# A change to a kernel

A Trainium2 kernel in Tile. Each change is traced through the code before it is run; then its result is given, and at the end why.

## The inputs

From the reference program:

~~~python
D_MODEL = 1024
BATCH = 1
SEQ = 128
DEPTH = 1
DEC_BATCH = 1
DEC_SEQ = 512
PAST_LEN = 128
GRID_W = 64
N_HEADS = 8
N_KV_HEADS = 2
HEAD_DIM = 128
KV_REP = N_HEADS // N_KV_HEADS
ATTN_W = N_HEADS * HEAD_DIM
KV_W = N_KV_HEADS * HEAD_DIM
ROPE_THETA = 10000.0
Q_BLOCK = 128
CONV_W = D_MODEL
CONV_K = 3
D_INNER = 2 * D_MODEL
SSD_HEADDIM = 64
N_SSD_HEADS = D_INNER // SSD_HEADDIM
N_SSD_GROUPS = 8
SSD_HPG = N_SSD_HEADS // N_SSD_GROUPS
D_STATE = 128
SSD_CONV_DIM = D_INNER + 2 * N_SSD_GROUPS * D_STATE
CHUNK = 128
D_FF = -(-8 * D_MODEL // 768) * 256
N_BRANCH = 3
IN_SIZES = (ATTN_W, KV_W, KV_W, CONV_W, CONV_W, CONV_W, D_INNER, SSD_CONV_DIM, 2 * N_SSD_HEADS, N_BRANCH * D_MODEL)
IN_DIM = sum(IN_SIZES)
EPS = 1e-6
kernel_name = 'hybrid_gated_attn_conv_ssd_diffusion_step'
_drawn_inputs = setup_inputs
def setup_inputs(seed: int = 0) -> dict:
    key = jax.random.key(seed)
    ks = iter(jax.random.split(key, 40))
    f32 = jnp.float32
    def nrm(shape, scale):
        return jax.random.normal(next(ks), shape, f32) * scale
    dt0 = jnp.exp(jax.random.uniform(next(ks), (DEPTH, 2, N_SSD_HEADS), f32, np.log(1e-3), np.log(1e-1)))
    return {
        'x_prompt': nrm((BATCH, SEQ, D_MODEL), 1.0),
        'x_sample': nrm((DEC_BATCH, DEC_SEQ, D_MODEL), 1.0),
        'c': nrm((DEC_BATCH, D_MODEL), 1.0),
        'cache_k': nrm((DEC_BATCH, DEPTH, PAST_LEN, N_KV_HEADS, HEAD_DIM), 1.0),
        'cache_v': nrm((DEC_BATCH, DEPTH, PAST_LEN, N_KV_HEADS, HEAD_DIM), 1.0),
        'state_ssd': nrm((DEC_BATCH, DEPTH, 2, N_SSD_HEADS, SSD_HEADDIM, D_STATE), 0.1),
        'c_ctx': nrm((D_MODEL,), 1.0),
        'ada_w': nrm((DEPTH, D_MODEL, 6 * D_MODEL), 0.5 * D_MODEL ** -0.5),
        'ada_b': nrm((DEPTH, 6 * D_MODEL), 0.02),
        'norm1_g': 1.0 + nrm((DEPTH, D_MODEL), 0.02),
        'norm2_g': 1.0 + nrm((DEPTH, D_MODEL), 0.02),
        'w_in': nrm((DEPTH, D_MODEL, IN_DIM), D_MODEL ** -0.5),
        'q_norm_g': 1.0 + nrm((DEPTH, HEAD_DIM), 0.02),
        'k_norm_g': 1.0 + nrm((DEPTH, HEAD_DIM), 0.02),
        'w_attn_o': nrm((DEPTH, ATTN_W, D_MODEL), ATTN_W ** -0.5),
        'conv_w': nrm((DEPTH, CONV_K, CONV_W), CONV_K ** -0.5),
        'w_conv_o': nrm((DEPTH, CONV_W, D_MODEL), CONV_W ** -0.5),
        'ssd_conv_w': nrm((DEPTH, CONV_K, SSD_CONV_DIM), CONV_K ** -0.5),
        'ssd_conv_b': nrm((DEPTH, SSD_CONV_DIM), 0.02),
        'ssd_dt_bias': dt0 + jnp.log(-jnp.expm1(-dt0)),
        'ssd_a_log': jnp.log(jax.random.uniform(next(ks), (DEPTH, 2, N_SSD_HEADS), f32, 1.0, 16.0)),
        'ssd_d': 1.0 + nrm((DEPTH, N_SSD_HEADS), 0.1),
        'ssd_norm_g': 1.0 + nrm((DEPTH, D_INNER), 0.02),
        'w_ssd_o': nrm((DEPTH, D_INNER, D_MODEL), D_INNER ** -0.5),
        'w_merge': nrm((DEPTH, D_MODEL, D_MODEL), D_MODEL ** -0.5),
        'ffn_w1': nrm((DEPTH, D_MODEL, 2 * D_FF), D_MODEL ** -0.5),
        'ffn_w2': nrm((DEPTH, D_FF, D_MODEL), D_FF ** -0.5),
    }
def setup_inputs(seed=0):
    import zlib
    import numpy as np
    out = dict(_drawn_inputs(seed))
    spreads = {}
    factors = {'cache_k': 8.0,
     'cache_v': 8.0,
     'state_ssd': 3.678,
     'norm2_g': 8.0,
     'q_norm_g': 8.0,
     'k_norm_g': 8.123,
     'ssd_d': 8.0,
     'ssd_norm_g': 21.422}
    for name, (base, spread) in spreads.items():
        noise = np.random.default_rng([zlib.crc32(name.encode()), seed]).standard_normal(out[name].shape)
        drawn = base * np.exp(spread * noise) if base else spread * noise
        out[name] = __import__('jax').numpy.asarray(drawn.astype(out[name].dtype))
    for name, factor in factors.items():
        out[name] = (out[name] * factor).astype(out[name].dtype)
    return out
~~~

## The kernel

This version passes the check below. Parts that the changes do not touch are left out, as marked.

~~~python
from contextlib import ExitStack, contextmanager
import numpy as np
import concourse.bass as bass
import concourse.tile as tile
from concourse import mybir
from concourse._compat import with_exitstack
F32 = mybir.dt.float32
F32R = mybir.dt.float32r
AF = mybir.ActivationFunctionType
ALU = mybir.AluOpType
AX = mybir.AxisListType
P = 128
D = 1024
KB = D // P
NLAT = 512
NCTX = 128
T = NLAT + NCTX
NT = T // P
HT = T // 2
# ... lines 20 to 24 left out
HP = 64
NS = 128
GW = HPG * HP
DFF = 2816
EPS = 1e-6
SCALE = HD ** -0.5
# ... lines 31 to 37 stand in the diff
C_SIN = C_COS + 4 * P
C_END = C_SIN + 4 * P
def f32(t):
    return t.bitcast(F32)
class Op:
    def __init__(self, hi, lo):
        self.hi, self.lo = hi, lo
    def __getitem__(self, i):
        return Op(self.hi[i], self.lo[i])
class Weights:
    def __init__(self, tiles):
# ... lines 49 to 54 stand in the diff
        self.tile = pool.tile
@with_exitstack
def layer_kernel(
    ctx: ExitStack,
    tc: tile.TileContext,
    consts, xF, cF, crows, cols, ada1, ada2, rows, w_dt, w_k, w_v, w_q, w_cv, w_x, w_bc, w_z,
    w_gt, w_ao, w_co, w_so, w_mg, w_f1, w_f2, cacheKT, cacheV, state,
    outF, new_k, new_v, new_s,
):
    nc = tc.nc
    pe, act, dve, pool = nc.tensor, nc.scalar, nc.vector, nc.gpsimd
    mult, add, sub = ALU.mult, ALU.add, ALU.subtract
    uid = [0]
    def nm(s):
        uid[0] += 1
        return f"{s}_{uid[0]}"
    const = ctx.enter_context(tc.tile_pool(name="const", bufs=1))
    hpool = ctx.enter_context(tc.tile_pool(name="hpool", bufs=2 * KB))
    wp = ctx.enter_context(tc.tile_pool(name="wp", bufs=2))
    fs = ctx.enter_context(tc.tile_pool(name="fs", bufs=8))
    dr = ctx.enter_context(tc.tile_pool(name="dr", bufs=1, space=bass.MemoryType.DRAM))
    def slot(p=None, tag="s", dt=F32, bufs=None):
        kw = {} if bufs is None else {"bufs": bufs}
        return (p or fs).tile([P, T], dt, tag=tag, name=nm(tag), **kw)
# ... lines 79 to 86 left out
    pv_ = {}
    for k, n in (("ab", 48), ("n1", 8), ("n2", 8), ("xcw", 96), ("xcb", 32), ("cw", 24), ("sg", 16)):
        pv_[k] = par[:, o:o + n]
        o += n
    rws = const.tile([P, rows.shape[0]], F32, name="rws")
    gq, gk = rws[:, 0:128], rws[:, 128:256]
# ... lines 93 to 97 left out
    A1 = const.tile([P, KB, 2], F32, name="A1")
    A2 = const.tile([P, KB, 2], F32, name="A2")
    ssq = const.tile([P, NT, NG], F32, name="ssq")
    D_o = dr.tile([NHEAD, P, T], F32, name="D_o")
    D_c = dr.tile([KB, P, T], F32, name="D_c")
# ... lines 103 to 108 stand in the diff
    def mx():
        return psums[-1].tile([P, 512], F32, tag="mx", name=nm("mx"), bufs=8 - 2 * psums[-1].n_acc)
    @contextmanager
    def psum(n_acc):
        with tc.tile_pool(name=nm("psum"), bufs=2, space=bass.MemoryType.PSUM) as p:
            psums.append(PsumPool(p, n_acc))
            yield
            psums.pop()
    def split(hi_t, lo_t, src, scale=None):
        if scale is None:
            act.copy(hi_t, src)
            dve.tensor_tensor(lo_t, src, f32(hi_t), op=sub)
        else:
            act.mul(hi_t, src, scale)
            dve.scalar_tensor_tensor(lo_t, src, scale, f32(hi_t), op0=mult, op1=sub)
        return Op(hi_t, lo_t)
    def wtiles(shape):
        out = []
        for tag in ("wh", "wl"):
# ... lines 128 to 130 left out
            out.append(t[:, :n].rearrange(f"p ({names}) -> p {names}", **dict(zip("abc", shape))))
        return Op(*out)
    def wraw(src, a, b, n=256):
        t = wp.tile([P, 4, 256], F32, tag="wr", name=nm("wr"), bufs=3)
        nc.sync.dma_start(t[:, :b - a, :n], src[:, a:b])
        return t[:, :b - a, :n]
    def wload(src, k=KB, n=256, urgent=True):
        out = []
        for a in range(0, k, 4):
            b = min(a + 4, k)
            raw, w = wraw(src, a, b, n), wtiles((b - a, n))
            with ExitStack() as pr:
                if urgent:
                    pr.enter_context(tc.high_priority())
                split(w.hi, w.lo, raw)
            out.append(w)
        return Weights(out)
    def qraw(src, a):
        t = wp.tile([P, 2, 4, P], F32, tag="wr", name=nm("wr"), bufs=3)
        nc.sync.dma_start(t, src[:, a])
        return t
    def qload(src):
        out = []
        for a in range(2):
            raw, w = qraw(src, a), wtiles((2, 4, P))
# ... lines 156 to 162 stand in the diff
        w = [wtiles((2, 4, P)) for _ in range(4)]
        with tc.high_priority():
            pool.tensor_tensor(s31[:, 1], r0[:, 1], r1[:, 1], op=add)
            pool.tensor_tensor(s31[:, 0], r0[:, 0], r0[:, 1], op=add)
            pool.tensor_tensor(s24[:, 0], s31[:, 1], r0[:, 0], op=add)
            pool.tensor_tensor(s24[:, 1], s24[:, 0], r1[:, 0], op=add)
            split(w[0].hi[:, 0], w[0].lo[:, 0], r0[:, 0])
            split(w[0].hi[:, 1], w[0].lo[:, 1], s24[:, 0])
            split(w[1].hi, w[1].lo, s31)
            split(w[2].hi, w[2].lo, r1)
            split(w[3].hi[:, 0], w[3].lo[:, 0], s24[:, 1])
        return w
    def sunit(src, forms, uv):
        w = sload(src)
        a, b, c, d = (mx()[:, :HT] for _ in range(4))
        u, v = uv[:, 0], uv[:, 1]
        def product(out, q, form, more=False):
            for i in range(KB // 2):
                l, x = w[q // 2][:, q % 2, i], forms[form][i]
                for j, (y, z) in enumerate(((l.hi, x.hi), (l.hi, x.lo), (l.lo, x.hi))):
                    pe.matmul(out, y, z, start=not more and i == 0 and j == 0, stop=i == KB // 2 - 1 and j == 2,
                              skip_group_check=True)
        def first(f, *args, **kw):
            with tc.high_priority():
                f(*args, **kw)
        def quarters(g):
            product(a, 0, "B11")
            first(act.copy, u, a)
            product(b, 1, "T2")
            first(dve.tensor_tensor, u, u, b, op=sub)
            product(c, 2, "T3")
            first(dve.tensor_tensor, v, c, u, op=sub)
            product(d, 3, "T1")
            first(dve.tensor_tensor, g[:, 3], v, d, op=sub)
            product(a, 4, "B21", True)
            product(c, 5, "T4", True)
            first(dve.tensor_tensor, g[:, 2], c, u, op=sub)
            product(d, 6, "B22", True)
# ... lines 201 to 206 stand in the diff
        pe.matmul(out, l.lo, r.hi, start=False, stop=stop)
    def bank(ps, e):
        return ps[e][:, :HT] if isinstance(ps, tuple) else ps[:, e, :HT]
    def fblock(ps, w, m, b, k, halves=(0, 1), first=True, last=True, start=0):
        for i in range(start, k):
            l = w[:, i, m * P:(m + 1) * P]
            for j, (x, y) in enumerate(((l.hi, b[i].hi), (l.hi, b[i].lo), (l.lo, b[i].hi))):
                for e in halves:
                    pe.matmul(bank(ps, e), x, y[:, e * HT:(e + 1) * HT], start=first and i == 0 and j == 0,
                              stop=last and i == k - 1 and j == 2)
    def fparts(ps, w, m):
        fblock(ps, w, m, h, KB // 2, last=False)
        yield
        fblock(ps, w, m, h, KB, first=False, start=KB // 2)
    def flat(ps):
        return ps.rearrange("p a b -> p (a b)")[:, :T]
    def hv(ps):
        return ps[:, :, :HT]
    def v2(t):
        return t.rearrange("p (a b) -> p a b", a=2)
    def tblock(out, b, blk, w, n=256):
        for i in range(KB):
            mm3(out, b[i][:, blk * P:(blk + 1) * P], w[:, i, :n], i == 0, i == KB - 1)
    def rms_scale(dst, src, n, tmp_pool):
        t = tmp_pool.tile(list(src.shape), F32, tag="rms", name=nm("rms"))
        dve.tensor_scalar(t, src, 1.0 / n, EPS, op0=mult, op1=add)
        pool.tensor_tensor(dst, t, half[:src.shape[0], :src.shape[1]], op=ALU.pow)
    def rowcast(rs, parts, tmp):
        pr = acc()
        lo, hi = parts[0][0], parts[-1][0] + parts[-1][1]
# ... lines 237 to 253 left out
    with tc.tile_pool(name="start", bufs=10) as sp, psum(2):
# ... lines 255 to 267 left out
        act.activation(th, cf, AF.Tanh, scale=0.5)
# ... lines 269 to 281 left out
        def modulation_split(k):
# ... lines 283 to 285 left out
            for i in range(0, KB, 4):
                split(ah[:, i:i + 4], al[:, i:i + 4], aw[:, i:i + 4])
            aws[k] = Op(ah, al)
        def modulation(k):
            pm, w = mx(), aws.pop(k)
            n = 4 if k in ADA_SPLIT else 2
            for i in range(KB):
                if k in ADA_SPLIT:
                    pe.matmul(pm[:n, :256], cr4[:, i, :], w.hi[:, i, :], start=i == 0, stop=False)
                    pe.matmul(pm[:n, :256], cr4[:, i, :], w.lo[:, i, :], start=False, stop=i == KB - 1)
# ... lines 296 to 298 left out
            act.copy(rows1[k][:n, :], pm[:n, :256])
        def modulated(k):
            pt = mx()
# ... lines 302 to 304 left out
            dve.tensor_tensor(mod1[:, k], pt[:, :4].rearrange("p (e s) -> p e s", s=2),
                              pv_["ab"][:, k:16:8].unsqueeze(2).to_broadcast([P, 2, 2]), op=add)
            dve.tensor_scalar(A1[:, k], mod1[:, k, 1], 1.0, pv_["n1"][:, k:k + 1], op0=add, op1=mult)
            hk = slot(sp, "sq", bufs=3)
            for s, (a, n) in enumerate(SEGS):
# ... lines 310 to 315 stand in the diff
            if k + 1 < KB and k + 1 not in aws:
                modulation_load(k + 1)
            if k + 1 in ADA_SPLIT:
                modulation_split(k + 1)
            if k == 1:
# ... lines 321 to 329 left out
    nlc = const.tile([P, NT, W64], F32, name="nlc")
    eas = const.tile([P, NT, W64], F32, name="eas")
    dte = const.tile([P, NT, W64], F32, name="dte")
    cd = const.tile([P, NT, W64], F32, name="cd")
    cw2 = const.tile([P, 128], F32, name="cw2")
    dve.tensor_scalar(cw2[:, :96], pv_["xcw"], 0.5, None, op0=mult)
    dve.tensor_scalar(cw2[:, 96:], pv_["xcb"], 0.5, None, op0=mult)
    def decays():
        N = NT * W64
        c3 = lambda x: x.rearrange("p (c n) -> p c n", n=W64)
        w = wload(w_dt, n=W64)
        ps = acc()
        for i in range(KB):
            l = w[:, i, :W64]
            for j, (x, y) in enumerate(((l.hi, h[i].hi), (l.hi, h[i].lo), (l.lo, h[i].hi))):
# ... lines 345 to 375 left out
        yield
        pa = mx()
        dirs = lambda x, d: x.rearrange("p (c g d r) -> p c g d r", d=2, g=NG, c=NT)[:, :, :, d, :]
        for d, tri in ((0, tri_f), (1, tri_b)):
            for c in range(NT):
                pe.matmul(dirs(pa[:, :N], d)[:, c], tri, dirs(v, d)[:, c], start=True, stop=True)
        dve.tensor_copy(acs, pa[:, :N])
        pt = mx()
        pe.matmul(pt[:, :N], ones, v, start=True, stop=True)
        dve.tensor_copy(tot, pt[:, :N])
        yield
# ... lines 387 to 389 left out
        dve.tensor_tensor(tot, tot, acs, op=sub)
# ... lines 391 to 394 left out
        dve.tensor_tensor(flat2(nlc), q, acs, op=sub)
        at = acc()
        for t in range(NT):
            pe.transpose(flat(at)[:W64, t * P:(t + 1) * P], acs[:, t * W64:(t + 1) * W64], ident)
        asb = slot()
# ... lines 400 to 438 stand in the diff
            dve.scalar_tensor_tensor(t[:, a + 1:a + n], x[:, a:a + n - 1], w0, t[:, a + 1:a + n], op0=mult, op1=add)
            dve.scalar_tensor_tensor(t[:, a:a + n - 1], x[:, a + 1:a + n], w2, t[:, a:a + n - 1], op0=mult, op1=add)
# ... lines 441 to 452 stand in the diff
        nc.sync.dma_start(cs, consts[:, C_COS:])
        cos = lambda t: cs[:, t * P:(t + 1) * P]
        sin = lambda t: cs[:, (4 + t) * P:(5 + t) * P]
        NKT = T + P
        kT = [Op(ap.tile([P, NKT], F32R, name=nm("kh"), bufs=1), ap.tile([P, NKT], F32R, name=nm("kl"), bufs=1))
              for _ in range(NKV)]
        vv = Op(ap.tile([P, 6, 256], F32R, name="vh", bufs=1), ap.tile([P, 6, 256], F32R, name="vl", bufs=1))
        def heads_norm_rope(w, g, store=None, out=None, eager=False):
            raw = ap.tile([P, NT, 256], F32, tag="raw", name=nm("raw"))
            out.append(raw)
            s = ap.tile([P, 2 * NT], F32, tag="ss", name=nm("ss"))
            r = ap.tile([P, 2 * NT], F32, tag="rr", name=nm("rr"))
            def norm(ts):
                c = slice(2 * ts[0], 2 * ts[-1] + 2)
                rms_scale(r[:, c], s[:, c], HD, ap)
                for t in ts:
                    for j in range(2):
                        x = raw[:, t, j * P:(j + 1) * P]
                        dve.scalar_tensor_tensor(x, x, r[:, 2 * t + j:2 * t + j + 1], g, op0=mult, op1=mult)
                if store is not None and ts[-1] == NT - 1:
                    nc.sync.dma_start(store, raw[:, NT - 1, :])
                for t in ts:
                    if t < 4:
                        rope(t)
            def rope(t):
                x = raw[:, t, :].rearrange("p (h d) -> p h d", h=2)
                y = ap.tile([P, 2, P], F32, tag="tmp", name=nm("rot"), bufs=3)
                xv = x.rearrange("p h (i two) -> p h i two", two=2)
                yv = y.rearrange("p h (i two) -> p h i two", two=2)
                sv = sin(t).rearrange("p (i two) -> p i two", two=2)
                for e in range(2):
                    dve.tensor_tensor(yv[:, :, :, e], xv[:, :, :, 1 - e],
                                      sv[:, :, e].unsqueeze(1).to_broadcast([P, 2, 64]), op=mult)
                dve.tensor_tensor(x, x, cos(t).unsqueeze(1).to_broadcast([P, 2, P]), op=mult)
                dve.tensor_tensor(x, x, y, op=add)
            for t in range(NT):
                pq = mx()
                tblock(pq[:, :256], h, t, w)
                sq = ap.tile([P, 256], F32, tag="tmp", name=nm("sq"), bufs=3)
                act.copy(raw[:, t, :], pq[:, :256])
                for j in range(2):
                    act.activation(sq[:, j * P:(j + 1) * P], raw[:, t, j * P:(j + 1) * P], AF.Square,
                                   accum_out=s[:, 2 * t + j:2 * t + j + 1])
                if eager:
                    norm([t])
                yield
            if not eager:
                norm(range(NT))
        def heads_T(raw, j, pieces):
            pt = acc()
            for t in range(NT):
                pe.transpose(flat(pt)[:, t * P:(t + 1) * P], raw[:, t, j * P:(j + 1) * P], ident)
            for dst, a, n in pieces:
                split(dst.hi, dst.lo, flat(pt)[:, a:a + n])
        kraw = []
        run(heads_norm_rope(wload(w_k), gk, new_k, kraw, True))
        wv = wload(w_v, urgent=False)
        for t in range(NT):
            pq = mx()
            tblock(pq[:, :256], h, t, wv)
            split(vv.hi[:, t, :], vv.lo[:, t, :], pq[:, :256])
            if t == NT - 1:
                vo = ap.tile([P, 256], F32, tag="tmp", name="vo", bufs=3)
                dve.tensor_copy(vo, pq[:, :256])
                nc.sync.dma_start(new_v, vo)
        cv = ap.tile([P, 256], F32, tag="tmp", name="cv", bufs=3)
        nc.sync.dma_start(cv, cacheV)
        split(vv.hi[:, 5, :], vv.lo[:, 5, :], cv)
        def scores(head, qT, qb):
# ... lines 522 to 528 stand in the diff
                for l, r, first, last in ((q.hi, kT[g].hi, True, False), (q.hi, kT[g].lo, False, False),
                                          (q.lo, kT[g].hi, False, True)):
                    for e in range(2):
                        pe.matmul(ps[:, e, :HT], l, r[:, P + e * HT:P + (e + 1) * HT], start=first, stop=last)
                sc, po, ax = hv(ps), v2(pr), AX.XY
            else:
                nk = P
                mm3(ps[:, 0, :P], q, kT[g][:, :P], True, True)
                sc, po, ax = ps[:, 0, :P], pr[:, :P], AX.X
            dve.tensor_reduce(m[:, 0:1], sc, op=ALU.max, axis=ax, negate=True)
            dve.tensor_scalar(m[:, 1:2], m[:, 0:1], SCALE, None, op0=mult)
            act.activation(po, sc, AF.Exp, bias=m[:, 1:2], scale=SCALE, accum_out=m[:, 2:3])
            dve.reciprocal(m[:, 3:4], m[:, 2:3])
            act.mul(pr[:, :nk], pr[:, :nk], m[:, 3:4])
            return pr[:, :nk]
        def probs_T(pr):
            pt = acc()
            for i in range(pr.shape[1] // P):
                pe.transpose(flat(pt)[:, i * P:(i + 1) * P], pr[:, i * P:(i + 1) * P], ident)
            return flat(pt)[:, :pr.shape[1]]
        class Head:
            def __init__(self, head, qT):
                self.head, self.qT, self.g = head, qT, head // (NHEAD // NKV)
            def score(self, qb):
                self.pr = getattr(self, "pr", {})
                self.pr[qb] = scores(self.head, self.qT, qb)
            def turn(self, qb):
                pt = probs_T(self.pr.pop(qb))
                if qb == 4:
                    self.cT = Op(ap.tile([P, P], F32R, tag="cTh", name=nm("cTh"), bufs=1),
                                 ap.tile([P, P], F32R, tag="cTl", name=nm("cTl"), bufs=1))
                    split(self.cT.hi, self.cT.lo, pt)
                    return
                if qb % 2 == 0:
                    self.pT = Op(ap.tile([P, NT, 256], F32R, tag="pTh", name=nm("pTh")),
                                 ap.tile([P, NT, 256], F32R, tag="pTl", name=nm("pTl")))
                i = qb % 2
                split(self.pT.hi[:, :, i * P:(i + 1) * P], self.pT.lo[:, :, i * P:(i + 1) * P],
                      pt.rearrange("p (s q) -> p s q", q=P))
            def values(self, qb):
                v = vv[:, :, self.g * HD:(self.g + 1) * HD]
                if qb == 1:
                    self.po, self.ob = mx(), slot()
                if qb < 4:
                    if qb % 2:
                        for s in range(NT):
                            mm3(self.po[:, (qb - 1) * P:(qb + 1) * P], v[:, s if s < 4 else 5, :], self.pT[:, s, :],
                                s == 0, s == NT - 1)
                        if qb == 3:
                            act.copy(self.ob[:, :NLAT], self.po)
                else:
                    pc = mx()
                    mm3(pc[:, :P], v[:, 4, :], self.cT, True, True)
                    act.copy(self.ob[:, NLAT:], pc[:, :P])
                    nc.sync.dma_start(D_o[self.head], self.ob)
        def q_T(raw, j):
            qT = Op(slot(ap, "qh", F32R, 3), slot(ap, "ql", F32R, 3))
            heads_T(raw, j, ((qT, 0, T),))
            return qT
        def keys_T(j):
            heads_T(kraw[0], j, ((kT[j][:, P:P + NLAT], 0, NLAT), (kT[j][:, :P], NLAT, P)))
            ck = ap.tile([P, P], F32, tag="ck", name=nm("ck"), bufs=1)
            nc.sync.dma_start(ck, cacheKT[j])
            split(kT[j].hi[:, T:], kT[j].lo[:, T:], ck)
        raws = {0: []}
        for n, _ in enumerate(heads_norm_rope(wload(w_q[0]), gq, None, raws[0], True)):
# ... lines 595 to 626 stand in the diff
                    assert i // 2 in done
                    heads.append(Head(i, q_T(raws[i // 2][0], i % 2)))
# ... lines 629 to 641 stand in the diff
            for wsrc, names in ((w_x[g], ("x0", "x1")), (w_bc[g], ("B", "C"))):
                w = wload(wsrc)
                for m, name in enumerate(names):
                    blk = 2 * g + m if name[0] == "x" else (16 + g if name == "B" else 24 + g)
                    ps = acc()
                    fblock(ps, w, m, h, KB)
                    xr, t, th = slot(), slot(gp, name), slot()
                    act.copy(v2(xr), hv(ps))
                    act.activation(v2(t), hv(ps), AF.Identity, bias=cw2[:, 96 + blk:97 + blk],
                                   scale=cw2[:, 3 * blk + 1:3 * blk + 2])
                    shifts(t, xr, cw2[:, 3 * blk:3 * blk + 1], cw2[:, 3 * blk + 2:3 * blk + 3])
                    act.activation(th, t, AF.Tanh)
                    dve.scalar_tensor_tensor(t, th, 1.0, t, op0=add, op1=mult)
                    out[name] = t
                    yield
            w = wload(w_z[g])
            zs = out["z"] = gp.tile([P, NT, GW], F32, tag="zs", name=nm("zs"))
            for t in range(NT):
                pz = mx()
                tblock(pz[:, :GW], h, t, w)
                th = gp.tile([P, GW], F32, tag="zt", name=nm("zt"))
                act.activation(th, pz[:, :GW], AF.Tanh, scale=0.5)
                dve.scalar_tensor_tensor(zs[:, t, :], th, 1.0, pz[:, :GW], op0=add, op1=mult)
                if t % 2:
                    yield
            yield
        def heads(t):
# ... lines 669 to 804 left out
    ph = ctx.enter_context(tc.tile_pool(name="ph", bufs=27))
# ... lines 806 to 810 left out
    def split_slots(raw, pl, scale=None, tag="s"):
        return split(slot(pl, tag, F32R), slot(pl, tag, F32R), raw, scale)
    def load_op(src, pl, tag="s"):
# ... lines 814 to 840 left out
        for _ in range(n):
# ... lines 842 to 849 left out
    def load_set(i):
        src, k0 = sets[i][:2]
# ... lines 852 to 856 left out
        if (br, k) not in gates:
# ... lines 858 to 862 left out
    for n, (i, mt) in enumerate(order):
        _, _, wo, br = sets[i]
# ... lines 865 to 895 left out
    run(mods)
    g1, sh2, sc2, g2 = (mod2[:, 8 * i:8 * i + 8, :] for i in range(4))
    modulation_pool.close()
    ff = ctx.enter_context(tc.tile_pool(name="ff", bufs=2))
    def quads():
        return ff.tile([P, 4, HT], F32, tag="g4", name=nm("g4"), bufs=4)
    x1 = []
    for k in range(KB):
        xr = slot(ph)
        nc.sync.dma_start(xr, xF[:, k, :])
        x1.append(xr)
    BLKS = ([(0, P, 0), (P, P, 1), (2 * P, HT - 2 * P, 2)], [(HT, P, 0), (HT + P, P, 1), (HT + 2 * P, HT - 2 * P, 2)])
    def gated_add(dst, ps, gcol, k, halves):
        for e, a, n, s in PIECES:
            if e in halves:
                dve.scalar_tensor_tensor(dst[:, a:a + n], bank(ps, e)[:, a - e * HT:a - e * HT + n], gcol[:, k, s:s + 1],
                                         dst[:, a:a + n], op0=mult, op1=add)
    def merge_half(e):
        sl = slice(e * HT, (e + 1) * HT)
        sq = slot(ph)
        for mt in range(4):
            w = wload(w_mg[mt])
            for m in range(2):
                k = 2 * mt + m
                ps = acc()
                fblock(ps, w, m, mops, KB, halves=(e,))
                gated_add(x1[k], ps, g1, k, (e,))
                q = slot() if k else sq
                act.activation(q[:, sl], x1[k][:, sl], AF.Square)
# ... lines 925 to 933 stand in the diff
        rr = rstd_row(sq, BLKS[e], pt2, fs)
        names = ("B11", "B21") if e == 0 else ("B12", "B22")
        for n in names:
            hf[n], forms[n] = quads(), [None] * 4
        for i in range(KB // 2):
            for n, k in zip(names, (i, i + 4)):
                t, y = slot(), hf[n][:, i]
                for f, a, c, s in PIECES:
                    if f == e:
                        x = t[:, a:a + c]
                        dve.scalar_tensor_tensor(x, x1[k][:, a:a + c], A2[:, k, s:s + 1], rr[:, a:a + c], op0=mult, op1=mult)
# ... lines 945 to 966 stand in the diff
    def hidden(i, raws):
        aops[i] = [split_slots(t, fs) for t in raws]
    sq0 = list(merge_half(0))[-1]
    second = merge_half(1)
    for n in range(2):
        next(second)
    norm_half(0, sq0)
    sq1 = list(second)[-1]
    wg, wu = qload(w_f1[0, 0]), qload(w_f1[1, 0])
    pss = [acc() for _ in range(4)]
    for n, (w, m) in enumerate(((wg, 0), (wg, 1), (wu, 0), (wu, 1))):
# ... lines 978 to 984 stand in the diff
    for ps in pss[:2]:
        th = slot(ph)
        act.activation(v2(th), hv(ps), AF.Tanh, scale=0.5)
        dve.scalar_tensor_tensor(v2(th), v2(th), 1.0, hv(ps), op0=add, op1=mult)
        ths.append(th)
    for th, ps in zip(ths, pss[2:]):
        dve.scalar_tensor_tensor(v2(th), v2(th), 0.5, hv(ps), op0=mult, op1=mult)
    hidden(0, ths)
    banks.close()
    ctx.enter_context(psum(0))
    def ff_gate(i):
        g, th = quads(), quads()
        uv = v2(slot(ph))
        a = sunit(w_f1[0, i], forms, uv)(g)
        act.activation(th[:, 0], a, AF.Tanh, scale=0.5)
        act.activation(th[:, 1:], g[:, 1:], AF.Tanh, scale=0.5)
# ... lines 1001 to 1003 left out
    def ff_up(i, th):
        g = quads()
        uv = v2(slot(ph))
        a = sunit(w_f1[1, i], forms, uv)(g)
# ... lines 1008 to 1010 left out
        hidden(i, (t[:, :T], t[:, T:]))
# ... lines 1012 to 1014 left out
        for mt in range(4):
# ... lines 1016 to 1054 left out
def _wt(w, n=256):
    k, m = w.shape
    return np.ascontiguousarray(w.reshape(k // P, P, m // n, n).transpose(2, 1, 0, 3))
def _quarters(w):
    t = _wt(w)
    return t.reshape(*t.shape[:2], 2, 4, 2, P).transpose(0, 1, 2, 4, 3, 5)
def _colblk(v):
    return np.ascontiguousarray(v.reshape(-1, P).T)
_INS = ["consts", "xF", "cF", "crows", "cols", "ada1", "ada2", "rows", "w_dt", "w_k", "w_v", "w_q", "w_cv", "w_x",
        "w_bc", "w_z", "w_gt", "w_ao", "w_co", "w_so", "w_mg", "w_f1", "w_f2", "cacheKT", "cacheV", "state"]
_OUTS = [((KB, P, T), "float32"), ((P, 256), "float32"), ((P, 256), "float32"), ((NG, P, 2 * GW), "float32")]
def _layout(i):
# ... lines 1067 to 1071 left out
    o = {"q": 0, "k": 1024, "v": 1280, "cb": 1536, "z": 4608, "xs": 6656, "B": 8704, "C": 9728, "dt": 10752,
         "g": 10816}
    sl = lambda k, n, s=0: w[:, o[k] + s:o[k] + s + n]
    bc = np.concatenate([np.concatenate([sl("B", NS, g * NS), sl("C", NS, g * NS)], axis=1) for g in range(NG)], axis=1)
    xcw = a["ssd_conv_w"][0]
    f1 = a["ffn_w1"][0]
    gdr = lambda v: np.moveaxis(v.reshape(*v.shape[:-1], NG, HPG), -3, -2)
    d = {
        "consts": _consts(),
        "xF": x.T.reshape(KB, P, T).transpose(1, 0, 2),
        "cF": cc.reshape(2, KB, P).transpose(2, 1, 0),
        "crows": cc,
        "cols": np.concatenate([
            _colblk(a["ada_b"][0]), _colblk(a["norm1_g"][0]), _colblk(a["norm2_g"][0]),
            xcw.reshape(3, 32, P).transpose(2, 1, 0).reshape(P, 96), _colblk(a["ssd_conv_b"][0]),
            a["conv_w"][0].reshape(3, KB, P).transpose(2, 1, 0).reshape(P, 24), _colblk(a["ssd_norm_g"][0])], axis=1),
        "ada1": _wt(ada[:, :2 * D].reshape(D, 2, KB, P).transpose(0, 2, 1, 3).reshape(D, 2 * D)),
        "ada2": ada[:, 2 * D:].T.reshape(32, P, D),
        "rows": np.concatenate([a["q_norm_g"][0], a["k_norm_g"][0], gdr(a["ssd_dt_bias"][0]).reshape(-1),
                                gdr(a["ssd_a_log"][0]).reshape(-1), a["ssd_d"][0]]),
        "w_dt": _wt(gdr(sl("dt", 64).reshape(D, 2, 32)).reshape(D, 64), 64)[0],
# ... lines 1093 to 1103 stand in the diff
        "w_mg": _wt(a["w_merge"][0]),
        "w_f1": _quarters(f1).reshape(2, 11, P, 2, 2, 4, P),
        "w_f2": _wt(a["ffn_w2"][0]),
        "cacheKT": a["cache_k"][0, 0].transpose(1, 2, 0),
        "cacheV": a["cache_v"][0, 0].reshape(P, 256),
        "state": a["state_ssd"][0, 0].reshape(2, NG, HPG, HP, NS).transpose(1, 4, 0, 2, 3).reshape(NG, NS, 2, GW),
    }
    return {k: np.ascontiguousarray(d[k]) for k in _INS}
def kernel(**inputs):
    import concourse.bacc as bacc
    from concourse.bass_utils import run_bass_kernel_spmd
    nc = bacc.Bacc("TRN2", target_bir_lowering=False, num_devices=1, dynamic_dma_scratch_size=1024)
    arrays, args = {}, []
    for name, arr in _layout(inputs).items():
        arrays[f"in_{name}_dram"] = arr
        args.append(nc.dram_tensor(f"in_{name}_dram", arr.shape, mybir.dt.from_np(arr.dtype), kind="ExternalInput").ap())
    for i, (shape, dtype) in enumerate(_OUTS):
        args.append(nc.dram_tensor(f"out_{i}_dram", shape, mybir.dt.from_np(np.dtype(dtype)), kind="ExternalOutput").ap())
# ... lines 1122 to 1125 left out
    yt = y.reshape(D, T).T
    y_sample = np.ascontiguousarray(yt[:NLAT])[None]
    y_prompt = np.ascontiguousarray(yt[NLAT:])[None]
    new_k = nk.reshape(1, 1, NCTX, NKV, HD)
    new_v = nv.reshape(1, 1, NCTX, NKV, HD)
    new_s = np.ascontiguousarray(ns.reshape(NG, NS, 2, HPG, HP).transpose(2, 0, 3, 4, 1)).reshape(
        1, 1, 2, NG * HPG, HP, NS)
    return y_prompt, y_sample, new_k, new_v, new_s
~~~

## The check

Each version is built for the chip and then run in the instruction-level simulator with its race detector on. The run must end, and the outputs must be finite and agree with the reference within bounds. A version can fail by a data race, a semaphore race, a deadlock, NaN or inf, wrong values, a read of memory that it has not written, or a refusal by the build. The simulator fills memory that was never written with NaN and refuses most reads of bytes that still belong to an earlier tile. Tile gives a tile its slot at its first write; tiles of one tag take their slots in the order in which the code first writes them, while other ready work may be reordered; a deadlock over slots is found when the kernel is built. The race detector takes semaphore waits and drains, with what follows from them, as order. Queue order serves between TensorE's matmuls and transposes, except in the row-tile case below; on another engine it does not order a compute instruction's write after an earlier compute instruction's read, whatever the distance. It also counts as data races, when nothing orders them, two engines on one PSUM bank and 32-partition quadrant, reads included; two matmuls from different row tiles of one tiling mode into one bank and quadrant; and two Pool instructions in which different Q7 cores both read or both write the same 16 partitions, the cores being counted from each operand's start partition. A wait on an engine's compute instruction covers its earlier compute instructions. Most reads of SBUF or PSUM bytes last written under another tensor's name are refused, padding included.

## Change 1, to the kernel above

~~~diff
--- before.py
+++ after.py
@@ -31,7 +31,6 @@
 SEGS = ((0, NLAT), (NLAT, NCTX))
 PIECES = ((0, 0, HT, 0), (1, HT, NLAT - HT, 0), (1, NLAT, NCTX, 1))
 FF_PARTS = ((0, 1), (2, 3), (4, 5), (6, 7), (8, 9), (10,))
-ATT_FILL = 2
 ADA_SPLIT = (3, 5)
 C_ID, C_U, C_L, C_ONE, C_MF, C_MB = (i * P for i in range(6))
 C_COS = 6 * P
@@ -49,6 +48,9 @@
         self.tiles = tiles
     def __getitem__(self, i):
         return self.tiles[i[1] // 4][i[0], i[1] % 4, i[2]]
+class Quarters(Weights):
+    def __getitem__(self, i):
+        return self.tiles[i[1] // 4][i[0], i[2].start // P, i[1] % 4]
 class PsumPool:
     def __init__(self, pool, n_acc):
         self.pool, self.n_acc = pool, n_acc
@@ -103,6 +105,7 @@
     D_y = dr.tile([16, P, T], F32, name="D_y")
     D_a = dr.tile([64, T], F32, name="D_a")
     D_g = dr.tile([3 * KB, P, T], F32, name="D_g")
+    D_h = dr.tile([KB, P, T], F32, name="D_h")
     psums = []
     def acc():
         return psums[-1].tile([P, 2, 512], F32, tag="acc", name=nm("acc"), bufs=psums[-1].n_acc)
@@ -156,7 +159,7 @@
             with tc.high_priority():
                 split(w.hi, w.lo, raw)
             out.append(w)
-        return out
+        return Quarters(out)
     def sload(src):
         r0, r1 = qraw(src, 0), qraw(src, 1)
         s31, s24 = (wp.tile([P, 2, 4, P], F32, tag="ws", name=nm("ws"), bufs=2) for _ in range(2))
@@ -201,6 +204,22 @@
             first(dve.tensor_tensor, g[:, 1], u, d, op=add)
             return a
         return quarters
+    def half_op(p, tag, bufs=None):
+        t = slot(p, tag, F32R, bufs)
+        return Op(t[:, :HT], t[:, HT:])
+    def sum_forms(forms, quarter, new):
+        for n in ("T1", "T2", "T3", "T4"):
+            forms[n] = [None] * 4
+        for i in range(KB // 2):
+            b11, b12, b21, b22 = (quarter(n, i) for n in ("B11", "B12", "B21", "B22"))
+            t12, t34 = v2(slot()), v2(slot())
+            pool.tensor_tensor(t12[:, 0], b11, b12, op=sub)
+            pool.tensor_tensor(t12[:, 1], t12[:, 0], b22, op=add)
+            pool.tensor_tensor(t34[:, 0], b12, b22, op=sub)
+            pool.tensor_tensor(t34[:, 1], b21, t12[:, 1], op=sub)
+            for n, t in (("T1", t12[:, 0]), ("T2", t12[:, 1]), ("T3", t34[:, 0]), ("T4", t34[:, 1])):
+                forms[n][i] = new()
+                split(forms[n][i].hi, forms[n][i].lo, t)
     def mm3(out, l, r, start, stop):
         pe.matmul(out, l.hi, r.hi, start=start, stop=False)
         pe.matmul(out, l.hi, r.lo, start=False, stop=False)
@@ -310,6 +329,7 @@
                 act.activation(hk[:, a:a + n], xs[k][:, a:a + n], AF.Identity, scale=A1[:, k, s:s + 1],
                                bias=mod1[:, k, 0, s:s + 1])
             split(h[k].hi, h[k].lo, hk)
+            nc.sync.dma_start(D_h[k], hk)
         for k in range(KB):
             if k not in aws:
                 modulation_load(k)
@@ -400,39 +420,12 @@
         act.copy(asb[:W64, :], flat(at)[:W64, :])
         nc.sync.dma_start(D_a, asb[:W64, :])
     def gate_proj(br, mt):
-        w = wload(w_gt[br, mt])
+        w = qload(w_gt[br, mt])
         for m in range(2):
             g, ps = slot(), acc()
             yield from fparts(ps, w, m)
             act.activation(v2(g), hv(ps), AF.Tanh, scale=0.5)
             nc.sync.dma_start(D_g[KB * br + 2 * mt + m], g)
-            yield
-    def conv_proj(i):
-        us, ts = [], []
-        w = wload(w_cv[1, i])
-        for m in range(2):
-            ps, u = acc(), slot()
-            yield from fparts(ps, w, m)
-            act.copy(v2(u), hv(ps))
-            us.append(u)
-            yield
-        w = wload(w_cv[2, i])
-        wc = pv_["cw"]
-        for m in range(2):
-            blk, u = 2 * i + m, us[m]
-            ps, t = acc(), slot()
-            yield from fparts(ps, w, m)
-            dve.tensor_tensor(v2(u), v2(u), hv(ps), op=mult)
-            act.mul(t, u, wc[:, 3 * blk + 1:3 * blk + 2])
-            shifts(t, u, wc[:, 3 * blk:3 * blk + 1], wc[:, 3 * blk + 2:3 * blk + 3])
-            ts.append(t)
-            yield
-        w = wload(w_cv[0, i])
-        for m in range(2):
-            ps = acc()
-            yield from fparts(ps, w, m)
-            dve.tensor_tensor(v2(ts[m]), v2(ts[m]), hv(ps), op=mult)
-            nc.sync.dma_start(D_c[2 * i + m], ts[m])
             yield
     def shifts(t, x, w0, w2):
         for a, n in SEGS:
@@ -441,12 +434,76 @@
     def run(gen):
         for _ in gen:
             pass
+    GATES = [(br, mt) for br in range(3) for mt in range(4)]
+    PLAIN, SPARE = GATES[:2], GATES[10:]
+    with tc.tile_pool(name="pj", bufs=2) as pj, psum(0):
+        def quads():
+            return pj.tile([P, 4, HT], F32, tag="g4", name=nm("g4"), bufs=6)
+        def rows_of(g):
+            return g.rearrange("p q n -> p (q n)")
+        forms = {"B11": [x[:, :HT] for x in h[:4]], "B12": [x[:, HT:] for x in h[:4]],
+                 "B21": [x[:, :HT] for x in h[4:]], "B22": [x[:, HT:] for x in h[4:]]}
+        hf = []
+        for k in range(KB):
+            t = slot(pj, "hf", bufs=KB)
+            nc.sync.dma_start(t, D_h[k])
+            hf.append(t)
+        def halves(n, i):
+            e = int(n[2]) - 1
+            return hf[i + 4 * (n[1] == "2")][:, e * HT:(e + 1) * HT]
+        def gate_store(br, mt, g):
+            for m in range(2):
+                nc.sync.dma_start(D_g[KB * br + 2 * mt + m], rows_of(g)[:, m * T:(m + 1) * T])
+        def plain_gate(br, mt):
+            w, g = qload(w_gt[br, mt]), quads()
+            for m in range(2):
+                ps = mx(), mx()
+                fblock(ps, w, m, h, KB)
+                for e in range(2):
+                    act.activation(g[:, 2 * m + e], bank(ps, e), AF.Tanh, scale=0.5)
+            gate_store(br, mt, g)
+        def sproj(src):
+            g = quads()
+            return sunit(src, forms, v2(slot(pj, "uv")))(g), g
+        def gate_unit(br, mt):
+            a, g = sproj(w_gt[br, mt])
+            act.activation(g[:, 0], a, AF.Tanh, scale=0.5)
+            act.activation(g[:, 1:], g[:, 1:], AF.Tanh, scale=0.5)
+            gate_store(br, mt, g)
+        def conv_units(i):
+            wc = pv_["cw"]
+            a, u = sproj(w_cv[1, i])
+            act.copy(u[:, 0], a)
+            yield
+            a, x = sproj(w_cv[2, i])
+            dve.tensor_tensor(u[:, 0], u[:, 0], a, op=mult)
+            dve.tensor_tensor(u[:, 1:], u[:, 1:], x[:, 1:], op=mult)
+            t = quads()
+            for m in range(2):
+                blk, sl = 2 * i + m, slice(m * T, (m + 1) * T)
+                act.mul(rows_of(t)[:, sl], rows_of(u)[:, sl], wc[:, 3 * blk + 1:3 * blk + 2])
+                shifts(rows_of(t)[:, sl], rows_of(u)[:, sl], wc[:, 3 * blk:3 * blk + 1], wc[:, 3 * blk + 2:3 * blk + 3])
+            yield
+            a, x = sproj(w_cv[0, i])
+            dve.tensor_tensor(t[:, 0], t[:, 0], a, op=mult)
+            dve.tensor_tensor(t[:, 1:], t[:, 1:], x[:, 1:], op=mult)
+            for m in range(2):
+                nc.sync.dma_start(D_c[2 * i + m], rows_of(t)[:, m * T:(m + 1) * T])
+            yield
+        plain_gate(*PLAIN[0])
+        sum_forms(forms, halves, lambda: half_op(pj, "T", 16))
+        plain_gate(*PLAIN[1])
+        todo = [x for x in GATES if x not in PLAIN + SPARE]
+        dec = decays()
+        for i in range(4):
+            for _ in conv_units(i):
+                next(dec, None)
+                if todo:
+                    gate_unit(*todo.pop(0))
+        run(dec)
     def spare_work():
-        for i in range(4):
-            yield from conv_proj(i)
-        for br in range(3):
-            for mt in range(4):
-                yield from gate_proj(br, mt)
+        for x in SPARE:
+            yield from gate_proj(*x)
     spare = spare_work()
     with tc.tile_pool(name="att", bufs=2) as ap, psum(3):
         cs = ap.tile([P, 8 * P], F32, name="cs", bufs=1)
@@ -522,7 +579,7 @@
             g = head // (NHEAD // NKV)
             q = qT[:, qb * P:(qb + 1) * P]
             ps = acc()
-            pr = slot(ap, "pr")
+            pr = slot(ap, "pr", bufs=4)
             m = ap.tile([P, 4], F32, tag="m", name=nm("m"), bufs=4)
             if qb < 4:
                 nk = T
@@ -595,32 +652,22 @@
             if n in (1, 3):
                 keys_T(n // 2)
         def between():
-            dec = decays()
             for i in range(1, 4):
                 raws[i] = []
                 while i > 1 and i not in ready:
-                    yield from more()
-                yield from heads_norm_rope(wload(w_q[i]), gq, None, raws[i])
+                    yield
+                for t, _ in enumerate(heads_norm_rope(wload(w_q[i]), gq, None, raws[i])):
+                    yield
+                    if t < NT - 1:
+                        yield
                 done.add(i)
-                if i == 1:
-                    yield from more()
-                    next(dec)
-                    yield
-                    next(dec)
-                if i == 2:
-                    next(dec)
-                    yield from more()
-                    run(dec)
             while True:
-                yield from more()
-        def more():
-            next(spare, None)
-            yield
+                yield
         ready, done = set(), set()
         fill = between()
         heads = [Head(0, q_T(raws[0][0], 0)), Head(1, q_T(raws[0][0], 1))]
         seq = [(i, qb) for i in range(NHEAD) for qb in range(5)]
-        for n in range(len(seq) + 2):
+        for n in range(len(seq) + 4):
             if n < len(seq):
                 i, qb = seq[n]
                 if qb == 0 and i >= 2:
@@ -629,13 +676,11 @@
                     ready.add(i // 2 + 1)
                 heads[i].score(qb)
             next(fill)
-            if n % ATT_FILL == 0:
-                next(spare, None)
-            if 2 <= n:
+            if 4 <= n:
+                i, qb = seq[n - 4]
+                heads[i].values(qb)
+            if 2 <= n <= len(seq) + 1:
                 i, qb = seq[n - 2]
-                heads[i].values(qb)
-            if 1 <= n <= len(seq):
-                i, qb = seq[n - 1]
                 heads[i].turn(qb)
     with tc.tile_pool(name="ssd", bufs=2) as gp, psum(2):
         def group_proj(g, out):
@@ -925,9 +970,6 @@
                 if k:
                     dve.tensor_tensor(sq[:, sl], sq[:, sl], q[:, sl], op=add)
                 yield sq if k == KB - 1 else None
-    def half_op(p, tag):
-        t = slot(p, tag, F32R)
-        return Op(t[:, :HT], t[:, HT:])
     forms = {}
     hf = {}
     def norm_half(e, sq):
@@ -945,22 +987,9 @@
                         act.activation(y[:, a - e * HT:a - e * HT + c], x, AF.Identity, bias=sh2[:, k, s:s + 1])
                 forms[n][i] = half_op(hpool, "h")
                 split(forms[n][i].hi, forms[n][i].lo, y)
-    def sum_forms():
-        for n in ("T1", "T2", "T3", "T4"):
-            forms[n] = [None] * 4
-        for i in range(KB // 2):
-            b11, b12, b21, b22 = (hf[n][:, i] for n in ("B11", "B12", "B21", "B22"))
-            t12, t34 = v2(slot()), v2(slot())
-            pool.tensor_tensor(t12[:, 0], b11, b12, op=sub)
-            pool.tensor_tensor(t12[:, 1], t12[:, 0], b22, op=add)
-            pool.tensor_tensor(t34[:, 0], b12, b22, op=sub)
-            pool.tensor_tensor(t34[:, 1], b21, t12[:, 1], op=sub)
-            for n, t in (("T1", t12[:, 0]), ("T2", t12[:, 1]), ("T3", t34[:, 0]), ("T4", t34[:, 1])):
-                forms[n][i] = half_op(ph, "s")
-                split(forms[n][i].hi, forms[n][i].lo, t)
     def plain_half(ps, w, m, e):
         for i in range(KB):
-            l, x = w[i // 4][:, m, i % 4], forms[("B11", "B21", "B12", "B22")[2 * e + i // 4]][i % 4]
+            l, x = w[:, i, m * P:(m + 1) * P], forms[("B11", "B21", "B12", "B22")[2 * e + i // 4]][i % 4]
             for j, (y, z) in enumerate(((l.hi, x.hi), (l.hi, x.lo), (l.lo, x.hi))):
                 pe.matmul(ps[:, e, :HT], y, z, start=i == 0 and j == 0, stop=i == KB - 1 and j == 2)
     aops = {}
@@ -978,7 +1007,7 @@
         plain_half(pss[n], w, m, 0)
         if n == 1:
             norm_half(1, sq1)
-    sum_forms()
+    sum_forms(forms, lambda n, i: hf[n][:, i], lambda: half_op(ph, "s"))
     for n, (w, m) in enumerate(((wg, 0), (wg, 1), (wu, 0), (wu, 1))):
         plain_half(pss[n], w, m, 1)
     ths = []
@@ -1093,11 +1122,11 @@
         "w_k": _wt(sl("k", 256))[0],
         "w_v": _wt(sl("v", 256))[0],
         "w_q": _wt(sl("q", 1024)),
-        "w_cv": _wt(sl("cb", 3072)).reshape(3, 4, P, KB, 256),
+        "w_cv": _quarters(sl("cb", 3072)).reshape(3, 4, P, 2, 2, 4, P),
         "w_x": _wt(sl("xs", 2048)),
         "w_bc": _wt(bc),
         "w_z": _wt(sl("z", 2048)),
-        "w_gt": _wt(sl("g", 3072)).reshape(3, 4, P, KB, 256),
+        "w_gt": _quarters(sl("g", 3072)).reshape(3, 4, P, 2, 2, 4, P),
         "w_ao": _wt(a["w_attn_o"][0]),
         "w_co": _wt(a["w_conv_o"][0]),
         "w_so": _wt(a["w_ssd_o"][0]).reshape(4, P, 2, KB, 256).transpose(2, 0, 1, 3, 4),
~~~

### Trace

1. The diff in order.
- `ATT_FILL` goes.
- `Quarters` adds an indexer for `qload` weights.
- `D_h` is a new DRAM tile, written in `modulated`.
- `half_op` and `sum_forms` move up and take parameters.
- `gate_proj` uses `qload`; `conv_proj` goes.
- A new block `pj` opens with `psum(0)`: tags `g4`, `hf`, `T`, `uv`. It runs gates, conv units and `decays()`.
- In `att`, `pr` gets 4 slots, `between` loses `decays` and spare work, `values` lags by 4 and `turn` by 2.
- `plain_half` uses the new index, and `w_cv` and `w_gt` get the quarter layout.

2. `ATT_FILL`: its only printed use, `if n % ATT_FILL == 0`, is deleted too. Closed.

3. `Quarters`: does `w[:, i, m*P:(m+1)*P]` pick the right block? `_quarters` gives (block, P, a, m, 4, P), and `qload` makes one (2,4,P) tile per a. For i=5, m=1 the lookup is `tiles[1][:, 1, 1]`, which is K block 5 and columns 128 to 255. For i=0, m=0 it is `tiles[0][:, 0, 0]`. `plain_half` now reads the same blocks as its old `w[i // 4][:, m, i % 4]`. Closed.

4. `D_h`: `nc.sync.dma_start(D_h[k], hk)` writes all [P,T] after both SEGS pieces of `hk` (512+128=640) are written. The read `nc.sync.dma_start(t, D_h[k])` is of a Tile DRAM tile, so Tile sets the semaphore between them. One queue alone would not order them, as the Trainium skill's DMA page says. `hk` has three slots and Tile tracks its release. Closed.

5. `sum_forms` in `pj`: `halves("B21", 2)` gives `hf[6][:, 0:320]` and `halves("B12", 2)` gives `hf[2][:, 320:640]`. Both match `forms`. Four names times four i need 16 `T` tiles, and `bufs` is 16. The Pool operands are all SBUF, with equal start partitions. Each half of `t12` is written before it is read. Closed.

6. `plain_gate`: `ps = mx(), mx()` is a tuple, which `bank` handles: `ps[e][:, :HT]`. The output is 320 fp32 in one bank. `g[:, 2*m+e]` is flat column m·640+e·320, and `rows_of` slices at m·T. The layout agrees. `sunit` leaves quarter 0 in `a` and writes g 1 to 3; `gate_unit` and `conv_units` write quarter 0 from `a`. Closed.

7. `decays()` under `psum(0)`: does every PSUM tile it asks for exist? The block opens with `tc.tile_pool(name="pj", bufs=2) as pj, psum(0)`, so `psums[-1].n_acc` is 0. The body of `decays` is not altered: hunks at 310 and 400 shift lines by 19 and 20, and the one added line is the `D_h` store. Its printed body has `w = wload(w_dt, n=W64)` and then `ps = acc()`. `acc` is `psums[-1].tile([P, 2, 512], F32, tag="acc", ..., bufs=psums[-1].n_acc)`, which is `bufs=0` here. Later `at = acc()` asks again.

8. Trips: at i=0, after the first `conv_units` yield, `next(dec, None)` enters `decays`, so `acc()` runs on the first trip. Its matmuls write `ps`, so a slot is needed. An acc tile is 2·512·4 = 4096 bytes, two banks. `mx` asks for 8 - 2·0 = 8 banks, the whole of PSUM (8 banks of 2 KiB, by the Trainium skill's PSUM page). If 0 stands, tag `acc` has no slot. If 0 falls back to the pool's `bufs=2`, that is 4 banks more, 12 of 8. Neither reading can place the tile. In the old code `decays` ran inside `psum(3)`, with three acc slots and two mx banks. This is a fault at build time on every schedule. Whether it appears as a refused count, no space, or a slot wait that never ends depends on the builder.

9. Space in `pj`: g4 6·5120=30720, hf 20480, T 40960, uv 5120, in all 97280 bytes. The `wh`/`wl` counts and part of `const` are in left-out lines, so no total can be formed.

10. `att` pipeline: score at n, turn at n-2, values at n-4, with values before turn. `pr` holds up to three live tiles of four slots. For head 0: turn(0) at n=2 makes `self.pT`; turn(1) at n=3 fills its second half; turn(2) at n=4 runs `if qb % 2 == 0: self.pT = Op(...)` and rebinds the name; values(1) comes at n=5. Does values(1) still see the first tile? `mm3(self.po[...], v..., self.pT[:, s, :], ...)` reads `self.pT`, now the second tile, whose columns 128 to 255 come only from turn(3), after values(1) in the same n=5. So it reads unwritten columns and the wrong queries' probabilities. Formerly values(1) at n=3 preceded turn(2) at n=3. This is a second, certain fault, but it needs a run.

11. The rest of `att`: `cT` for head i is made at n=5i+6, read at 5i+8 and rewritten at 5i+11, so one slot serves. `range(len(seq) + 4)` reaches n=43, which gives values for seq[39]; turn stops at n=41 with seq[39]. Raw head projections: five extra yields per `heads_norm_rope` give about 9 or 10 trips each; the exact `ready`/`done` wait is partly in printed code, and the assert guards it. Group 1 starts at n=0 and ends near n=9; it is first needed at n=10. With yields after tiles 0 to 4, two for the first four and one for the last, 9 `next` calls are spent, and the tenth, at n=9, finishes, sets `done` and passes on. `fill` at n=9 precedes the assert at n=10. Closed.

12. Weighing: the certain faults are `acc()` with zero slots beside eight `mx` banks, met while building, and the rebound `self.pT`, which would be met in the simulator as a read of unwritten bytes. The first comes sooner. A refusal by the builder over PSUM slots is the likeliest form, with a slot deadlock at build next and the unwritten read third. The forecast is that the build refuses this version at the accumulator tile in `decays`.

Verdict before the run: the build refuses it (chance of passing: 3 in 100).

### Result

The version deadlocked.

~~~text
DeadlockException: Deadlock detected!
Tile acc_162_884 (needed by I-885, InstMatmult from kernel.py::366) is waiting for a slot of tag 'acc' of pool 'psum_83'.
Tile wh_216_1251 (needed by I-1265, InstTensorCopy from kernel.py::122) is waiting for a slot of tag 'wh' of pool 'wp' (bufs=4); all of that tag's slots are held by wh_157_874, wh_160_880, wh_212_1247, wh_214_1249.
Tile wr_246_1512 (needed by I-1513, InstDMACopy from kernel.py::153) is waiting for a slot of tag 'wr' of pool 'wp' (bufs=3); all of that tag's slots are held by wr_209_1243, wr_226_1369, wr_227_1371.
Tile ws_229_1374 (needed by I-1385, InstTensorTensor from kernel.py::170) is waiting for a slot of tag 'ws' of pool 'wp' (bufs=2); all of that tag's slots are held by ws_211_1246, ws_228_1373.
If the tiles on a line above must be live at the same time, raise bufs= for their tag or give some of them another tag.
  line 1151, in kernel: with tile.TileContext(nc) as tc:
~~~

## Trying a fix

Steps 7 and 8 found it: `acc_162_884` is the tile of `decays`, and `psum_83` is `psum(0)`, which has no `acc` slot; the `wh`, `wr` and `ws` lines queue behind it. A repair must supply two banks. Step 10's rebound `self.pT` also needs mending.

~~~diff
--- before.py
+++ after.py
@@ -437,5 +437,5 @@
     GATES = [(br, mt) for br in range(3) for mt in range(4)]
     PLAIN, SPARE = GATES[:2], GATES[10:]
-    with tc.tile_pool(name="pj", bufs=2) as pj, psum(0):
+    with tc.tile_pool(name="pj", bufs=2) as pj, psum(1):
         def quads():
             return pj.tile([P, 4, HT], F32, tag="g4", name=nm("g4"), bufs=6)
@@ -607,4 +607,5 @@
             def __init__(self, head, qT):
                 self.head, self.qT, self.g = head, qT, head // (NHEAD // NKV)
+                self.pT = {}
             def score(self, qb):
                 self.pr = getattr(self, "pr", {})
@@ -618,8 +619,9 @@
                     return
                 if qb % 2 == 0:
-                    self.pT = Op(ap.tile([P, NT, 256], F32R, tag="pTh", name=nm("pTh")),
+                    self.pT[qb // 2] = Op(ap.tile([P, NT, 256], F32R, tag="pTh", name=nm("pTh")),
                                  ap.tile([P, NT, 256], F32R, tag="pTl", name=nm("pTl")))
                 i = qb % 2
-                split(self.pT.hi[:, :, i * P:(i + 1) * P], self.pT.lo[:, :, i * P:(i + 1) * P],
+                pT = self.pT[qb // 2]
+                split(pT.hi[:, :, i * P:(i + 1) * P], pT.lo[:, :, i * P:(i + 1) * P],
                       pt.rearrange("p (s q) -> p s q", q=P))
             def values(self, qb):
@@ -630,5 +632,5 @@
                     if qb % 2:
                         for s in range(NT):
-                            mm3(self.po[:, (qb - 1) * P:(qb + 1) * P], v[:, s if s < 4 else 5, :], self.pT[:, s, :],
+                            mm3(self.po[:, (qb - 1) * P:(qb + 1) * P], v[:, s if s < 4 else 5, :], self.pT[qb // 2][:, s, :],
                                 s == 0, s == NT - 1)
                         if qb == 3:
~~~

With `psum(1)`, `acc` has one slot of two banks and `mx` six, eight in all; `sunit` needs four `mx`. Each pair of query blocks keeps its own `pT`: pair 0 lives from n=2 to 5, pair 1 from 4 to 7, and the next head's first pair is written after the values of n=7, so two slots serve. The risks are left-out lines of `decays` that hold two `acc` tiles at once, and SBUF space. Chance of passing: 77 in 100.

The patched version passed the check.

The run confirms that `psum(1)` ends the deadlock and that the whole version agrees with the reference; it was not run on a chip. It cures the fault: the slot now exists, and no order is added beyond the slot waits of a smaller `mx` count. Given up are two of the eight `mx` slots in `pj`, where fewer products can wait to be read. The keyed `self.pT` hunks were never run alone, so their need rests on the code.

## Why change 1 failed

By the rule in the check, a tile gets its slot at its first write and a slot deadlock is found at build, so the `bufs=psums[-1].n_acc` in force where the work runs decides. Before the change `decays` ran under `psum(3)`, with three such slots.

For the second fault, a name read two trips late must still name the tile of its own pair. The old loop called `values` before the `turn` that rebound it.

On a chip. The build stops while the instructions are being ordered, so no program exists and nothing reaches a chip.

The trace in hindsight. Steps 7 and 8 reached the cause. Step 12 chose the wrong form: it ranked a refusal first, "with a slot deadlock at build next". Step 8 had left the form to the builder. The check's slot rule pointed to the deadlock: a tag of zero slots most naturally ends in a wait that nothing can end. The refusal rested on guesses that step 8 left open, a count of 0 that is refused or a fallback to `bufs=2` that finds no space; no stated rule supports either.

Step 11 miscounts: `if t < NT - 1` gives four extra yields, not five; its total of nine is right.

Step 10's second fault stands in the printed code, but no run showed it: the failing version stopped at the build. The patched version lacks it, since `self.pT[qb // 2]` keeps each pair's tile under its own key.

To carry over. When a block of generator work is moved under a pool whose slot count is a parameter, list every tag that the work asks for and evaluate its `bufs` there; as the messages show, a count of 0 means a first write that waits for ever, and a count below the number of tiles that must be live at once leads to the same wait.
